# A change to a kernel

A Trainium2 kernel in raw Bass. Each change is traced through the code before it is run; then its result is given, and at the end why.

## The inputs

From the reference program:

~~~python
D_MODEL = 1024
BATCH = 1
SEQ = 512
DEPTH = 1
DEC_BATCH = 8
DEC_SEQ = 8
PAST_LEN = 2048
PAGE_SIZE = 128
HEAD_DIM = 64
A_WINDOWS = (128, 512, 2048)
A_DILATIONS = (1, 4, 16)
A_GROUPS = 3
A_HEADS_PER_GROUP = 4
A_HEADS = A_GROUPS * A_HEADS_PER_GROUP
A_OUT = A_HEADS_PER_GROUP * HEAD_DIM
B_HEADS = 8
B_OUT = B_HEADS * HEAD_DIM
Q_BLOCK = 128
ROPE_THETA = 10000.0
RMS_EPS = 1e-6
FORGET_BIAS = 2.0
N_EXPERT_GROUPS = 4
EXPERTS_PER_GROUP = 8
INNER_TOP_K = 2
EXPERT_HIDDEN = 256
IN_SPLITS = (A_HEADS * HEAD_DIM, A_HEADS * HEAD_DIM, A_HEADS * HEAD_DIM, B_OUT, B_OUT, B_OUT, B_HEADS, D_MODEL, D_MODEL)
IN_WIDTH = sum(IN_SPLITS)
kernel_name = 'hybrid_dilated_fox_hmoe_step'
~~~

The reference program's inputs, by name, type and shape:

~~~text
x_prompt: float32 [1, 512, 1024]
x_sample: float32 [8, 8, 1024]
cache_a1_kv: float32 [1, 8, 128, 2, 4, 64]
cache_a2_kv: float32 [1, 8, 512, 2, 4, 64]
cache_a3_kv: float32 [1, 8, 2048, 2, 4, 64]
cache_b_k: float32 [1, 160, 128, 8, 64]
cache_b_v: float32 [1, 160, 128, 8, 64]
cache_b_logf: float32 [1, 160, 128, 8]
page_table: int32 [8, 16]
c_prompt: float32 [1, 1024]
c_sample: float32 [8, 1024]
w_ada: float32 [1, 1024, 6144]
b_ada: float32 [1, 6144]
g_pre_mix: float32 [1, 1024]
g_post_mix: float32 [1, 1024]
g_pre_ffn: float32 [1, 1024]
g_post_ffn: float32 [1, 1024]
w_in: float32 [1, 1024, 5896]
b_f: float32 [1, 8]
w_pa: float32 [1, 256, 1024]
w_pb: float32 [1, 512, 1024]
w_o: float32 [1, 1024, 1024]
w_router_group: float32 [1, 1024, 4]
b_router_group: float32 [1, 4]
w_router_expert: float32 [1, 4, 1024, 8]
b_router_expert: float32 [1, 4, 8]
w_exp_gate: float32 [1, 4, 8, 1024, 256]
w_exp_up: float32 [1, 4, 8, 1024, 256]
w_exp_down: float32 [1, 4, 8, 256, 1024]
~~~

## The kernel

This version passes the check below. Parts that the changes do not touch are left out, as marked.

~~~python
import numpy as np
import concourse.bass as bass
from concourse import mybir
from concourse.alu_op_type import AluOpType as ALU
from contextlib import ExitStack
F32 = mybir.dt.float32
I32 = mybir.dt.int32
U32 = mybir.dt.uint32
ACT = mybir.ActivationFunctionType
AX = mybir.AxisListType.X
ds = bass.ds
P = 128
D = 1024
KD = D // P
SEQ, NSEQ, DEC = 512, 8, 8
NS = NSEQ * DEC
NT = SEQ + NS
TILES = SEQ // P + 1
ROWS = [P] * (TILES - 1) + [NS]
PAST, PAGE = 2048, 128
PAGES = PAST // PAGE
POOL = 5 * NSEQ * PAGES // 4
HD = 64
GROUPS, AH, BH = 3, 4, 8
AW, BW = GROUPS * AH * HD, BH * HD
QA, KA, VA = 0, AW, 2 * AW
# ... lines 27 to 29 left out
CH = 8
# ... lines 31 to 33 left out
EPS = 1e-6
SCALE = HD ** -0.5
NEG = -1e30
WIN = (128, 512, 2048)
DIL = (1, 4, 16)
BUFROWS = [min(w, PAST) for w in WIN]
NG, NE, TOPK, HID = 4, 8, 2, 256
EXPERTS = NG * NE
SLOTS = 64
OVER = NT * TOPK // SLOTS
BLOCKS = EXPERTS + OVER
EXPERT_W = (2 * HID * D + HID * D) // P
W_SLOTS = 4
RING = 6
# ... lines 48 to 53 left out
class Link:
    def __init__(self, eng, sem):
        self.eng, self.sem, self.n, self.loop = eng, sem, 0, 0
    def __call__(self, ins):
        self.n += 1
        ins.then_inc(self.sem, 1)
        self.eng.wait_ge(self.sem, self.loop + self.n)
class Memory:
    def slot(self, u):
        return self.w[:, u * EXPERT_W:(u + 1) * EXPERT_W]
    def weights(self, b):
        return (self.slot(0), self.slot(2), self.slot(3), self.slot(1), self.turned[:, 0:EXPERT_W],
                self.mods[:, :, :].rearrange("p a n -> p (a n)"))[b % RING]
def build(nc, I, O):
    with ExitStack() as ctx:
        m = Memory()
        m.sb = lambda name, shape, dt=F32: ctx.enter_context(nc.sbuf_tensor(name, shape, dt))
# ... lines 71 to 75 left out
        m.mp, m.ms = m.mods[:, 0:3, :], m.mods[0:NS, 3:6, :]
        m.turned = m.sb("turned", [P, (KD + 6) * NT])
        by_chunk = m.turned[:, :].rearrange("p (k n) -> p k n", n=NT)
# ... lines 79 to 85 stand in the diff
        m.k_in = [ctx.enter_context(nc.semaphore(f"k_in{b}")) for b in range(KV_RING)]
        m.win_in = [ctx.enter_context(nc.semaphore(f"window_v_in{b}")) for b in range(KV_RING)]
        m.wp_in = [ctx.enter_context(nc.semaphore(f"w_p{q}")) for q in range(4)]
        with ExitStack() as attn:
            sa = lambda name, shape, dt=F32: attn.enter_context(nc.sbuf_tensor(name, shape, dt))
# ... lines 91 to 97 left out
            with ExitStack() as proj:
                sp_ = lambda name, shape, dt=F32: proj.enter_context(nc.sbuf_tensor(name, shape, dt))
                m.logf = sp_("logf", [P, TILES, BH])
                m.st = sp_("silu_cond", [P, KD, 32])
                phase_a(nc, I, O, m)
                phase_b(nc, I, O, m)
            phase_c(nc, I, O, m)
# ... lines 105 to 112 stand in the diff
        phase_d(nc, I, O, m)
        phase_e(nc, I, O, m)
        phase_f(nc, I, O, m)
def constants():
    half = HD // 2
# ... lines 118 to 120 left out
    pos[SEQ:NT] = PAST + np.tile(np.arange(DEC), NSEQ)
# ... lines 122 to 125 left out
    cls, blk = q // 32, q % 32
# ... lines 127 to 135 left out
    row = np.arange(P)
# ... lines 137 to 146 left out
    pg, col = np.arange(P)[:, None], np.arange(P)[None, :]
    before = ((pg // PAGES == col // PAGES) & (pg < col)).astype(np.float32)
# ... lines 149 to 164 left out
def scale_of(m, i, slot):
    return m.mp[:, slot, :] if i < TILES - 1 else m.ms[:, slot, :]
# ... lines 167 to 180 left out
def phase_a(nc, I, O, m):
    with ExitStack() as ctx:
        sb = lambda name, shape, dt=F32: ctx.enter_context(nc.sbuf_tensor(name, shape, dt))
        used = []
        def sem(name):
            used.append(ctx.enter_context(nc.semaphore("a_" + name)))
            return used[-1]
        RING = 2
# ... lines 189 to 201 left out
        sq = m.qkv[:, :, D:2 * D]
        t1 = brow[:, :, :].rearrange("p a n -> p (a n)")[:, 0:AW].rearrange("p (h e) -> p h e", e=HD // 2)
        t2 = brow[:, :, :].rearrange("p a n -> p (a n)")[:, AW:2 * AW].rearrange("p (h e) -> p h e", e=HD // 2)
        con, cond, bias_in, rope_in = [sem(n) for n in ("const", "cond", "bias", "rope")]
        row_in = [sem(f"rows{i}") for i in range(TILES)]
        piece_in = [sem(f"ada_in{u}") for u in range(4)]
        chunk_in = [sem(f"chunk{b}") for b in range(RING)]
        silu, ada, mod_out, mod_t, gain_t, gain_ok, cols_ok = [sem(n) for n in (
# ... lines 210 to 217 stand in the diff
        lg_in, lg_exp, lg_ln = sem("lg_in"), sem("lg_exp"), sem("lg_ln")
        block = ctx.enter_context(nc.Block(no_gpsimd_drain=True))
        last = TILES - 1
        assert CH == NSEQ
# ... lines 222 to 226 left out
        def _(sp):
# ... lines 228 to 241 left out
            for s in range(CH):
                if s < RING:
                    sp.wait_ge(ada, KD - 2 + 2 * s)
                else:
                    sp.wait_ge(proj, TILES * (s - RING + 1))
                sp.dma_start(ring[s % RING][:, 0:KD * CW], I["w_qkv"][s]).then_inc(chunk_in[s % RING], 16)
# ... lines 248 to 257 stand in the diff
                pe.wait_ge(piece_in[k % 4], 16 * (k // 4 + 1))
                for j in range(ADA_A):
                    mm = nc.tensor.matmul(m.banks[7][32 * j:32 * j + 32, :], st[:, k, :], piece_buf[k % 4][:, j, :], start=k == 0, stop=k == KD - 1)
                mm.then_inc(ada, 1)
            def turn_rows(i):
                pe.wait_ge(normed, i + 1)
                for b in range(2):
# ... lines 265 to 269 left out
                    mm.then_inc(turned, 1)
            pe.wait_ge(silu, 2)
# ... lines 272 to 300 left out
        def _(act):
# ... lines 302 to 314 left out
            for i in range(TILES):
                act.wait_ge(row_in[i], 16)
                nc.scalar.activation(sq[0:ROWS[i], i, :], x[0:ROWS[i], i, :], ACT.Square,
                                     accum_out=ssq[0:ROWS[i], 0, i:i + 1]).then_inc(sum_sq, 1)
# ... lines 319 to 321 left out
            for i in range(TILES):
                act.wait_ge(turned, 2 * i + 2)
                nc.scalar.activation(m.hT[:, 4:8, i * P:i * P + ROWS[i]],
                                     T(i, 1)[:, :].rearrange("p (k r) -> p k r", r=P)[:, :, 0:ROWS[i]], ACT.Copy).then_inc(hT_a, 1)
# ... lines 326 to 331 left out
            with act.Fori(0, CH) as c:
                for i in range(1, TILES, 2):
                    act.wait_ge(proj, c * TILES + i + 1)
                    nc.scalar.activation(m.qkv[:, i, ds(c * CW, CW)], m.banks[i][:, 0:CW], ACT.Copy).then_inc(out_a, 1)
            act.wait_ge(lg_in, 1)
            own(nc.scalar.activation(lt[:, 2, :], lt[:, 1, :], ACT.Exp, scale=-1.0))
# ... lines 338 to 344 stand in the diff
                z = m.qkv[0:ROWS[i], i, part * AW:(part + 1) * AW].rearrange("p (h e) -> p h e", e=HD // 2)
                if n % 2 == 0:
                    pool.wait_ge(out_d, 3 * (ROPE_AFTER + 1))
# ... lines 348 to 352 left out
                nc.gpsimd.tensor_tensor(t2[0:ROWS[i]], z, sin, ALU.mult).then_inc(sin_part, 1)
# ... lines 354 to 444 left out
def phase_b(nc, I, O, m):
    with ExitStack() as ctx:
        sb = lambda name, shape, dt=F32: ctx.enter_context(nc.sbuf_tensor(name, shape, dt))
        def sem(name):
            m.finished.append(ctx.enter_context(nc.semaphore("b_" + name)))
            return m.finished[-1]
# ... lines 451 to 456 left out
        for n, (kind, p, i) in enumerate(JOBS):
# ... lines 458 to 478 left out
        both = sb("bias_or_qk", [P, BH * SEQ + 4 * SEQ])
# ... lines 480 to 495 left out
        S = lambda e, b: m.banks[2 * (e % 2) + b]
        PT = lambda b: m.banks[4 + b]
        OUT, ADA_BANK = m.banks[6], m.banks[7]
        mask_in, tri_in, stored, v_kept, v_in, zero = [sem(n) for n in ("masks", "tri", "stored", "v_kept", "v_far", "zeroed")]
# ... lines 500 to 502 left out
        turned, turn_a, turn_d = sem("turned"), sem("turn_act"), sem("turn_dve")
# ... lines 504 to 535 left out
        def _(sp):
# ... lines 537 to 544 left out
            def kept(g, part):
                keep, col = min(WIN[g], SEQ) // P, (KA, VA)[part]
# ... lines 547 to 738 left out
        def _(act):
# ... lines 740 to 764 left out
            def outputs(n):
# ... lines 766 to 769 left out
                elif kind == "a":
# ... lines 771 to 774 left out
                    for b in range(2):
                        nc.scalar.activation(nat[n % 2][:, HD * b:HD * (b + 1)], OUT[:, HD * b:HD * (b + 1)], ACT.Copy,
                                             scale=den[:, 1, n, b:b + 1]).then_inc(nat_out, 1)
# ... lines 778 to 840 left out
            def normed(n):
                dve.wait_ge(ex, 2 * n + 2)
                V.reciprocal(den[:, 1, n, :], den[:, 0, n, :]).then_inc(rd, 1)
                if JOBS[n][0] == "b":
                    dve.wait_ge(rd, n + 1)
                    for b in range(2):
                        s = ring[:, n % 3, b, 0:width(n)]
                        ins = V.tensor_scalar(s, s, den[:, 1, n, b:b + 1], None, ALU.mult)
                    ins.then_inc(nrm, 1)
# ... lines 850 to 900 left out
def phase_c(nc, I, O, m):
    RINGS = KV_RING
    R = P
# ... lines 904 to 914 left out
        kind, n = UNITS[u]
# ... lines 916 to 922 left out
    for u, (kind, n) in enumerate(UNITS):
# ... lines 924 to 952 left out
    with ExitStack() as ctx:
        sb = lambda name, shape, dt=F32: ctx.enter_context(nc.sbuf_tensor(name, shape, dt))
        sem = lambda name: ctx.enter_context(nc.semaphore("c_" + name))
# ... lines 956 to 958 left out
        bias = sb("bias", [R, PAST])
# ... lines 960 to 985 left out
        off = pt[:, 3, BH:2 * BH]
# ... lines 987 to 999 left out
        turned, kt_d, kt_a, scored, new_scored, s_out = [sem(n) for n in ("turned", "t_dve", "t_act", "scored", "new_scored", "score_out")]
# ... lines 1001 to 1007 left out
        S = lambda u, c: m.banks[4 + chunk_at[(u, c)] % 2]
# ... lines 1009 to 1069 left out
        def _(pool):
            nc.gpsimd.memset(ones, 1.0).then_inc(ones_ok, 1)
            pool.wait_ge(pcol_in, 16)
            pool.indirect_dma_start(out=lf, out_offset=None, in_=I["cache_b_logf"],
                                    in_offset=bass.IndirectOffsetOnAxis(ap=pt_col[:, 0:1], axis=0)).then_inc(lf_in, 16)
# ... lines 1075 to 1079 left out
            for k in range(N):
# ... lines 1081 to 1085 left out
                for j, s in enumerate(seqs(u)):
                    for y in range(2):
                        page = s * PAGES + 2 * g + y
                        pool.indirect_dma_start(out=vr[k % RINGS][2 * j + y], out_offset=None, in_=value_rows,
                                                in_offset=bass.IndirectOffsetOnAxis(ap=v_row[:, page:page + 1], axis=0)).then_inc(page_in[k % RINGS], 16)
# ... lines 1091 to 1093 left out
        def _(pe):
# ... lines 1095 to 1223 left out
            def gate_sums(n):
                x, half = n // 2, n % 2
# ... lines 1226 to 1270 left out
        def _(act):
# ... lines 1272 to 1281 left out
            def keep_gates(n):
                x, half = n // 2, n % 2
# ... lines 1284 to 1301 left out
            for t in range(T_END):
# ... lines 1303 to 1317 left out
                if t < N and t + 1 == base[STEPS[t][0] + 1]:
# ... lines 1319 to 1323 left out
                    nc.scalar.activation(sc[:, u % 2, 0:w], sc[:, u % 2, 0:w], ACT.Exp, bias=nm[:, u % 2:u % 2 + 1],
                                         accum_out=dn[:, u % 2, 0:1]).then_inc(ex, 1)
# ... lines 1326 to 1422 left out
def phase_d(nc, I, O, m):
    with ExitStack() as ctx:
        sb = lambda name, shape, dt=F32: ctx.enter_context(nc.sbuf_tensor(name, shape, dt))
        sem = lambda name: ctx.enter_context(nc.semaphore("d_" + name))
# ... lines 1427 to 1430 left out
        LAST = TILES - 1
        wp = m.slot(0).rearrange("p (k n) -> p k n", n=D)
        wo_first = m.slot(1).rearrange("p (k n) -> p k n", n=D)
        wo_rest = m.turned[:, KD * NT:KD * NT + (KD - KEEP) * D].rearrange("p (k n) -> p k n", n=D)
        tmp = m.slot(3)[:, 0:4 * HALF].rearrange("p (u b n) -> p u b n", u=2, b=2)
        GB = 5
# ... lines 1437 to 1443 stand in the diff
        br = sb("b_router", [P, LW])
        ss = sb("sums", [P, TILES, 8])
        eps = sb("eps", [P, 1])
# ... lines 1447 to 1456 left out
        tok = sb("row_numbers", [P, TILES])
# ... lines 1458 to 1466 left out
        at_slot = junk[:, 0:TOPK * TILES * SLOTS].rearrange("p (c i s) -> p c i s", c=TOPK, i=TILES)
        picked = row[:, 0:TOPK * TILES * EXPERTS].rearrange("p (c i e) -> p c i e", c=TOPK, i=TILES)
        at_block = row[:, 320:320 + TOPK * TILES * BLOCKS].rearrange("p (c i b) -> p c i b", c=TOPK, i=TILES)
        past = junk[:, 900:900 + TOPK * TILES * MORE].rearrange("p (x k) -> p x k", k=MORE)
        OWN = OVER // 3
# ... lines 1472 to 1477 stand in the diff
        h2_out = [sem(f"h2_out{b}") for b in range(2)]
        sig, y_pe, y_out, mixed = [sem(n) for n in ("sigmoid", "merge", "merge_read", "mixed")]
        wo_pe, rs, wo_out, x_ok, h_ok = [sem(n) for n in ("w_o_sums", "rstd", "w_o_read", "residual", "h2")]
        t_pe, t_d, t_a, lg_pe, lg_out, filled = [sem(n) for n in ("turned", "t_dve", "t_act", "logits", "logits_out", "filled")]
        ex_in, ex_out, oh_ok, rank_pe, at_ok, tab_pe = [sem(n) for n in ("exp_in", "exp_out", "onehots", "ranks", "positions", "table")]
        dve_own, act_own = sem("dve_own"), sem("act_own")
        block = ctx.enter_context(nc.Block(no_gpsimd_drain=True))
# ... lines 1485 to 1536 left out
        def _(pe):
# ... lines 1538 to 1602 left out
            for i in range(LAST - 1, TILES):
                nc.tensor.matmul(ranks(i), ones, cum[:, i - LAST + 1, :], start=True, stop=False)
                nc.tensor.matmul(ranks(i), strict, oh[:, 2, i, :], start=False, stop=True)
            nc.tensor.matmul(ranks(TILES), ones, cum[:, 1, :], start=True, stop=False)
            nc.tensor.matmul(ranks(TILES), ones, oh[:, 2, LAST, :], start=False, stop=True).then_inc(rank_pe, 1)
# ... lines 1608 to 1615 stand in the diff
            own = Link(act, act_own)
            def squares_of(i):
                rows = slice(0, ROWS[i])
                for h in range(2):
                    act.wait_ge(wo_pe, 2 * i + h + 1)
                    own(nc.scalar.activation(junk[rows, 0:512], m.banks[4 + 2 * (i % 2) + h][rows, :], ACT.Square, scale=1.0 / 32,
                                             accum_out=ss[rows, i, h:h + 1]))
                own(nc.scalar.activation(ss[rows, i, 2:3], ss[rows, i, 0:1], ACT.Identity, bias=eps[rows, :]))
                own(nc.scalar.activation(ss[rows, i, 3:4], ss[rows, i, 1:2], ACT.Ln, bias=ss[rows, i, 2:3]))
                nc.scalar.activation(ss[rows, i, 4:5], ss[rows, i, 3:4], ACT.Exp, scale=-0.5).then_inc(rs, 1)
            def squares_of_sum(i):
# ... lines 1627 to 1630 left out
                nc.scalar.activation(ss[rows, i, 7:8], ss[rows, i, 6:7], ACT.Exp, scale=-0.5).then_inc(rs, 1)
# ... lines 1632 to 1637 left out
            def softmaxes(batch, tiles):
# ... lines 1639 to 1641 left out
                nc.scalar.activation(f[:, 1, tiles], f[:, 0, tiles], ACT.Exp).then_inc(ex_out, 1)
# ... lines 1643 to 1647 left out
            act.wait_ge(filled, 1)
            for i in range(TILES):
# ... lines 1650 to 1653 left out
                if i == LAST - 1:
                    softmaxes(0, slice(0, LAST - 1))
            turned_out(LAST)
            softmaxes(1, slice(LAST - 1, TILES))
# ... lines 1658 to 1663 stand in the diff
            nc.gpsimd.memset(lg[:, :, NG:8], NEG).then_inc(filled, 1)
        @block.vector
        def _(dve):
            own = Link(dve, dve_own)
            V = nc.vector
            def merged(v):
                c, half = v // 2, v % 2
                dve.wait_ge(y_out, 2 * v + 2)
                V.tensor_tensor(mixT[:, c, half * HALF:(half + 1) * HALF], tmp[:, v % 2, 0, :], tmp[:, v % 2, 1, :], ALU.add).then_inc(mixed, 1)
            for v in range(2 * KD):
                c, half = v // 2, v % 2
# ... lines 1675 to 1678 left out
                for b in range(2):
                    V.tensor_tensor(tmp[:, v % 2, b, :], m.banks[2 * (v % 2) + b][:, 0:HALF], gb[:, c % GB, b, half * HALF:(half + 1) * HALF],
                                    ALU.mult).then_inc(y_out, 1)
                if v:
                    merged(v - 1)
            merged(2 * KD - 1)
            dve.wait_ge(x_in, 16 * TILES)
# ... lines 1686 to 1691 stand in the diff
                dve.wait_ge(rs, 2 * i + 1)
                for h in range(2):
                    c = slice(h * 512, h * 512 + 512)
                    V.scalar_tensor_tensor(row[rows, c], m.banks[4 + 2 * (i % 2) + h][rows, :], ss[rows, i, 4:5],
                                           scale_of(m, i, 0)[rows, c], ALU.mult, ALU.mult).then_inc(wo_out, 1)
                dve.wait_ge(wo_out, 2 * i + 2)
                V.tensor_tensor(m.x1[rows, i, :], m.x1[rows, i, :], row[rows, :], ALU.add).then_inc(x_ok, 1)
            def modulated(i):
                rows = slice(0, ROWS[i])
                dve.wait_ge(x_ok, i + 1)
                dve.wait_ge(rs, 2 * i + 2)
# ... lines 1703 to 1705 left out
                V.tensor_tensor(hrow[rows, i % 2, :], hrow[rows, i % 2, :], scale_of(m, i, 1)[rows], ALU.add).then_inc(h_ok, 1)
# ... lines 1707 to 1787 left out
            n_e, more, upto = (cnt[:, k, :] for k in range(3))
            rank, at0, q, blk, slot = (g[:, k, :, :] for k in (0, 2, 3, 4, 5))
            e = g[:, 1, :, :]
            flat = lambda x: x.rearrange("p c i -> p (c i)")
# ... lines 1792 to 1811 left out
            own(V.scalar_tensor_tensor(flat(blk), flat(q), 1.0, flat(blk), ALU.min, ALU.mult))
            own(V.tensor_tensor(flat(blk), flat(blk), flat(e), ALU.add))
            wide = lambda x, w: x.unsqueeze(2).to_broadcast([P, TOPK * TILES, w])
            V.tensor_tensor(at_slot.rearrange("p c i s -> p (c i) s"), iota[:].unsqueeze(1).to_broadcast([P, TOPK * TILES, SLOTS]),
                            wide(flat(slot), SLOTS), ALU.is_equal)
# ... lines 1817 to 1879 stand in the diff
            at_least(pe, s["tT_dve"], b)
            at_least(pe, s["tT_act"], b)
            nc.tensor.transpose(m.banks[7][:, 0:P], m.ident[:, :], m.ident[:, :])
            for k in range(KD):
                mm = nc.tensor.transpose(m.banks[k // 4][:, (k % 4) * SLOTS:(k % 4 + 1) * SLOTS], hg[:, p, k * P:(k + 1) * P],
                                         m.ident[0:SLOTS, 0:SLOTS])
            mm.then_inc(s["turned"], 1)
        def gate_up(pe, s, t, arrived):
            b, p, u = t.n, t.p, t.u
            pe.wait_ge(s["tT_dve"], b + 1)
            pe.wait_ge(s["tT_act"], b + 1)
            pe.wait_ge(arrived, t.round * 16 + 16)
            at_least(pe, s["act"], t.two_back)
            for k in range(KD):
                for x in range(2):
                    mm = nc.tensor.matmul(m.banks[2 + p][x * SLOTS:(x + 1) * SLOTS, 0:HID], hgT[:, k, :],
                                          m.weights(u)[:, (2 * k + x) * HID:(2 * k + x + 1) * HID], start=k == 0, stop=k == KD - 1)
            mm.then_inc(s["gu"], 1)
# ... lines 1898 to 1901 left out
            nc.tensor.transpose(m.banks[4][:, 0:P], ac[:, p, 1, :], m.ident[:, :]).then_inc(s["act_turned"], 1)
        def down(pe, s, t):
# ... lines 1904 to 1912 left out
        def rows_out(eng, copy, s, t, x, name):
# ... lines 1914 to 1916 left out
            copy(hgT[:, 4 * x:4 * x + 4, :], m.banks[x][:, 0:4 * SLOTS].rearrange("p (k r) -> p k r", r=SLOTS)).then_inc(s[name], 1)
        def act_silu(s, act, t):
            b, p = t.n, t.p
            act.wait_ge(s["gu"], b + 1)
            at_least(act, s["act"], t.two_back)
            nc.scalar.activation(ac[:, p, 0, :], m.banks[2 + p][:, 0:P], ACT.Silu).then_inc(s["silu"], 1)
        def act_mul(s, dve, t):
            b, p = t.n, t.p
            dve.wait_ge(s["silu"], b + 1)
            at_least(dve, s["act_turned"], t.two_back)
            nc.vector.tensor_tensor(ac[:, p, 1, :], m.banks[2 + p][:, P:2 * P], ac[:, p, 0, :], ALU.mult).then_inc(s["act"], 1)
        def actT_out(s, dve, t):
            b = t.n
            dve.wait_ge(s["act_turned"], b + 1)
            at_least(dve, s["down"], b)
            nc.vector.tensor_copy(acT[:, :, :].rearrange("p k r -> p (k r)"), m.banks[4][:, 0:HID // P * SLOTS]).then_inc(s["actT"], 1)
# ... lines 1933 to 2031 stand in the diff
        @block.scalar
        def _(act):
            copy = lambda o, i: nc.scalar.activation(o, i, ACT.Copy)
            def step(t, before, third):
                if before:
                    act_silu(S, act, before)
                if t:
# ... lines 2039 to 2048 stand in the diff
            further(act, body)
        @block.vector
        def _(dve):
            copy = lambda o, i: nc.vector.tensor_copy(o, i)
            def step(t, before, third):
                if third:
                    actT_out(S, dve, third)
                if t:
# ... lines 2057 to 2065 stand in the diff
            further(dve, body)
def phase_f(nc, I, O, m):
    with ExitStack() as ctx:
        sb = lambda name, shape, dt=F32: ctx.enter_context(nc.sbuf_tensor(name, shape, dt))
# ... lines 2070 to 2079 stand in the diff
            for i in range(TILES):
                sp.wait_ge(done, i + 1)
                dst = O["y_prompt"][i * P:(i + 1) * P, :] if i < TILES - 1 else O["y_sample"]
                sp.dma_start(dst, m.x1[0:ROWS[i], i, :]).then_inc(stored, 16)
            sp.wait_ge(stored, 16 * TILES)
# ... lines 2085 to 2128 stand in the diff
    a = {k: np.asarray(v) for k, v in inputs.items()}
    c = np.ascontiguousarray
    def tiles(w, parts):
# ... lines 2132 to 2136 left out
    w_in = a["w_in"][0]
    gates = w_in[:, QKV:]
    weg, weu, wed = (a[n][0].reshape(EXPERTS, *a[n].shape[-2:]) for n in ("w_exp_gate", "w_exp_up", "w_exp_down"))
    gu = np.stack([weg.reshape(EXPERTS, KD, P, 2, HID // 2), weu.reshape(EXPERTS, KD, P, 2, HID // 2)], axis=4)
    gu = gu.transpose(0, 2, 1, 3, 4, 5).reshape(EXPERTS, P, -1)
    down = wed.reshape(EXPERTS, HID // P, P, D).transpose(0, 2, 1, 3).reshape(EXPERTS, P, -1)
    ins = {
        "x_prompt": a["x_prompt"][0], "x_sample": a["x_sample"].reshape(NS, D),
        "cond": cond.reshape(32, KD, P).transpose(2, 1, 0),
        "w_ada": tiles(a["w_ada"][0], ADA),
        "b_ada": a["b_ada"][0].reshape(ADA // 4, 4, 512).transpose(1, 0, 2),
        "w_qkv": tiles(w_in[:, :QKV], CH), "w_gates": tiles(gates, 4), "b_f": a["b_f"][0],
# ... lines 2149 to 2169 left out
    arrays, I, O = {}, {}, {}
    for name, arr in ins.items():
        arrays["in_" + name] = arr = c(arr)
        I[name] = nc.dram_tensor("in_" + name, arr.shape, mybir.dt.from_np(arr.dtype), kind="ExternalInput").ap()
# ... lines 2174 to 2177 left out
    got = {name: r["out_" + name] for name in outs}
# ... lines 2179 to 2188 left out
~~~

## The check

Each version is built for the chip and then run in the instruction-level simulator with its race detector on. The run must end, and the outputs must be finite and agree with the reference within bounds. A version can fail by a data race, a semaphore race, a deadlock, NaN or inf, wrong values, a read of memory that it has not written, or a refusal by the build. The simulator fills memory that was never written with NaN and refuses most reads of bytes that still belong to an earlier tile. The race detector takes semaphore waits and drains, with what follows from them, as order. Queue order serves between TensorE's matmuls and transposes, except in the row-tile case below; on another engine it does not order a compute instruction's write after an earlier compute instruction's read, whatever the distance. It also counts as data races, when nothing orders them, two engines on one PSUM bank and 32-partition quadrant, reads included; two matmuls from different row tiles of one tiling mode into one bank and quadrant; and two Pool instructions in which different Q7 cores both read or both write the same 16 partitions, the cores being counted from each operand's start partition. A wait on an engine's compute instruction covers its earlier compute instructions. Most reads of SBUF or PSUM bytes last written under another tensor's name are refused, padding included.

## Change 1, to the kernel above

~~~diff
--- before.py
+++ after.py
@@ -79,7 +79,7 @@
         m.hT, m.oaT, m.obT = by_chunk[:, 0:KD, :], by_chunk[:, KD:KD + 2, :], by_chunk[:, KD + 2:KD + 6, :]
         m.banks = [ctx.enter_context(nc.psum_tensor(f"bank{b}", [P, 512], F32)) for b in range(8)]
         m.h2 = nc.dram_tensor("h2", (NT, D), F32, kind="Internal").ap()
-        m.y = nc.dram_tensor("y", (BLOCKS * SLOTS, D), F32, kind="Internal").ap()
+        m.y = nc.dram_tensor("y", (2 * TOPK * NT, D // 2), F32, kind="Internal").ap()
         m.gates = nc.dram_tensor("gates", (2 * D // P, P, NT), F32, kind="Internal").ap()
         m.terms = nc.dram_tensor("terms", (1 + NSEQ, 4 * D), F32, kind="Internal").ap()
         m.s_keep = ctx.enter_context(nc.semaphore("window_copied"))
@@ -105,8 +105,10 @@
         m.w_in = [ctx.enter_context(nc.semaphore(f"w_expert_in{u}")) for u in range(RING)]
         m.x1 = m.sb("x1", [P, TILES, D])
         m.wt = m.sb("weights", [P, TILES, TOPK])
-        m.posy = m.sb("y_rows", [P, TILES, TOPK], I32)
         m.tab = m.sb("slot_rows", [SLOTS, BLOCKS], I32)
+        m.dest = m.sb("slot_dest", [P, BLOCKS], I32)
+        m.hrow = m.sb("h2_rows", [P, 2, D])
+        m.picked = [ctx.enter_context(nc.semaphore(f"picked{i}")) for i in range(TILES)]
         m.gate2_in = ctx.enter_context(nc.semaphore("gate2_in"))
         m.ownf = m.sb("owner_f", [1, OVER + 1])
         m.owni = m.sb("owner", [1, OVER + 1], I32)
@@ -210,8 +212,6 @@
             "silu", "ada", "mod_out", "mod_turned", "gain_turned", "gain_cols", "mod_cols")]
         sum_sq, rstd, normed, turned, hT_d, hT_a, mod_d, mod_a = [sem(n) for n in (
             "sum_sq", "rstd", "normed", "turned", "hT_dve", "hT_act", "modulated_dve", "modulated_act")]
-        zeros, y_fill = sem("zeros"), sem("y_fill")
-        zero_rows = m.obT[0:SLOTS, :, :].rearrange("p a n -> p (a n)")[:, 0:D]
         proj, out_d, out_a = sem("proj"), sem("proj_dve"), sem("proj_act")
         dve_own, act_own, sin_part, cos_part, pool_half, dve_half = [sem(n) for n in (
             "dve_own", "act_own", "sin_part", "cos_part", "pool_half", "dve_half")]
@@ -248,10 +248,6 @@
                 for g in range(GROUPS):
                     keep = BUFROWS[g] - DEC
                     sp.dma_start(O[f"a{g + 1}_sample"][s, 0:keep, :], I[f"cache_a{g + 1}"][s, DEC:DEC + keep, :]).then_inc(m.s_keep, 16)
-                sp.wait_ge(zeros, 1)
-                for j in range(s * OVER // CH, (s + 1) * OVER // CH):
-                    sp.dma_start(m.y[(EXPERTS + j) * SLOTS:(EXPERTS + j + 1) * SLOTS, :], zero_rows).then_inc(y_fill, 16)
-            sp.wait_ge(y_fill, 16 * OVER)
         @block.tensor
         def _(pe):
             def ada_piece(k):
@@ -338,7 +334,6 @@
             nc.scalar.activation(lt[:, 3, :], lt[:, 2, :], ACT.Ln, bias=1.0).then_inc(lg_ln, 1)
         @block.gpsimd
         def _(pool):
-            nc.gpsimd.memset(zero_rows, 0.0).then_inc(zeros, 1)
             pool.wait_ge(rope_in, 32)
             for n in range(2 * TILES):
                 i, part = n // 2, n % 2
@@ -1437,7 +1432,7 @@
         gb = m.slot(2)[:, 0:GB * 2 * NT].rearrange("p (u b n) -> p u b n", u=GB, b=2)
         mixT = m.hT
         row = sb("mix_row", [P, D])
-        hrow = sb("h2_rows", [P, 2, D])
+        hrow = m.hrow
         junk = sb("squares", [P, D])
         h2T = sb("h2_t", [P, 2, KD, P])
         wr = sb("w_router", [P, KD, LW])
@@ -1472,6 +1467,9 @@
         assert 3 * OWN == OVER and OWN * EXPERTS <= 192
         own32 = row[0:1, 820:820 + OWN * EXPERTS].rearrange("p (j e) -> p j e", e=EXPERTS)
         steps = sb("steps", [P, MORE])
+        place = sb("row_places", [P, TOPK, TILES])
+        half_of = sb("row_half", [P, 1])
+        work = sb("table_work", [P, 4, BLOCKS])
         wp_in = m.wp_in
         g_in = [sem(f"gates{b}") for b in range(GB)]
         wo_in, x_in, con_in, term_in, rank_in = [sem(n) for n in ("w_o", "rows", "const", "terms", "rank_consts")]
@@ -1608,8 +1606,9 @@
             pe.wait_ge(at_ok, 1)
             for c in range(TOPK):
                 for i in range(TILES):
-                    mm = nc.tensor.matmul(m.banks[2][0:SLOTS, 0:BLOCKS], at_slot[:, c, i, :], at_block[:, c, i, :],
-                                          start=c + i == 0, stop=c == TOPK - 1 and i == LAST)
+                    for half in range(2):
+                        mm = nc.tensor.matmul(m.banks[2][half * SLOTS:(half + 1) * SLOTS, 0:BLOCKS], at_slot[:, c, i, :], at_block[:, c, i, :],
+                                              start=c + i == 0, stop=c == TOPK - 1 and i == LAST)
             mm.then_inc(tab_pe, 1)
         @block.scalar
         def _(act):
@@ -1658,6 +1657,8 @@
             act.wait_ge(ex_out, 4)
         @block.gpsimd
         def _(pool):
+            nc.gpsimd.memset(half_of[0:SLOTS, :], 0.0)
+            nc.gpsimd.memset(half_of[SLOTS:P, :], 1.0)
             nc.gpsimd.memset(lg[:], 0.0)
             nc.gpsimd.memset(eps[:], EPS).then_inc(filled, 1)
             pool.wait_ge(filled, 1)
@@ -1686,6 +1687,8 @@
             dve.wait_ge(term_in, 16 * (1 + NSEQ))
             dve.wait_ge(con_in, 16 * CONST)
             dve.wait_ge(filled, 2)
+            for c in range(TOPK):
+                V.tensor_scalar(place[:, c, :], tok[:], float(1 + c * NT), None, ALU.add)
             own(V.tensor_scalar(steps[:], iota[:, 1:1 + MORE], float(SLOTS), None, ALU.mult))
             def residual(i):
                 rows = slice(0, ROWS[i])
@@ -1817,63 +1820,64 @@
             own(V.tensor_tensor(at_block.rearrange("p c i b -> p (c i) b"), iota[:, 0:BLOCKS].unsqueeze(1).to_broadcast([P, TOPK * TILES, BLOCKS]),
                                 wide(flat(blk), BLOCKS), ALU.is_equal))
             for c in range(TOPK):
-                ins = V.tensor_tensor(at_block[:, c], at_block[:, c], tok[:].unsqueeze(2).to_broadcast([P, TILES, BLOCKS]), ALU.mult)
+                ins = V.tensor_tensor(at_block[:, c], at_block[:, c], place[:, c, :].unsqueeze(2).to_broadcast([P, TILES, BLOCKS]), ALU.mult)
             ins.then_inc(at_ok, 1)
-            own(V.scalar_tensor_tensor(flat(rank), flat(blk), float(SLOTS), flat(slot), ALU.mult, ALU.add))
-            for c in range(TOPK):
-                ins = V.tensor_copy(m.posy[:, :, c:c + 1].rearrange("p i a -> p (i a)"), rank[:, c, :])
-            own(ins)
+            found, s = m.banks[2], slice(0, SLOTS)
             dve.wait_ge(tab_pe, 1)
-            own(V.tensor_copy(m.tab[:], m.banks[2][0:SLOTS, 0:BLOCKS]))
+            V.tensor_scalar(work[s, 0, :], found[s, 0:BLOCKS], NT + 0.5, -float(NT), ALU.is_gt, ALU.mult)
+            own(V.tensor_scalar(work[:, 1, :], found[:, 0:BLOCKS], 0.5, 8192.0, ALU.is_lt, ALU.mult))
+            own(V.scalar_tensor_tensor(work[:, 2, :], found[:, 0:BLOCKS], -1.0, work[:, 1, :], ALU.add, ALU.add))
+            V.tensor_scalar(work[:, 3, :], work[:, 2, :], 2.0, half_of[:], ALU.mult, ALU.add)
+            own(V.tensor_tensor(work[s, 0, :], work[s, 0, :], work[s, 2, :], ALU.add))
+            V.tensor_copy(m.tab[:], work[s, 0, :])
+            own(V.tensor_copy(m.dest[:], work[:, 3, :]))
             shares(1, LAST - 1, TILES)
             for j in range(0, OVER, OWN):
                 own(V.tensor_tensor(own32, upto[0:1, :].unsqueeze(1).to_broadcast([1, OWN, EXPERTS]),
                                     later[:, j:j + OWN].unsqueeze(2).to_broadcast([1, OWN, EXPERTS]), ALU.is_le))
                 own(V.tensor_reduce(m.ownf[:, j:j + OWN], own32, AX, ALU.add))
             own(V.tensor_scalar(m.ownf[:, 0:OVER], m.ownf[:, 0:OVER], float(EXPERTS - 1), None, ALU.min))
-            own(V.tensor_scalar(m.ownf[:, OVER:OVER + 1], upto[0:1, EXPERTS - 1:EXPERTS], -float(EXPERTS), None, ALU.add))
+            own(V.tensor_scalar(m.ownf[:, OVER:OVER + 1], upto[0:1, EXPERTS - 1:EXPERTS], -float(EXPERTS + 1), 0.0, ALU.add, ALU.max))
             own(V.tensor_copy(m.owni[:], m.ownf[:]))
 def phase_e(nc, I, O, m):
     with ExitStack() as ctx:
         sb = lambda name, shape, dt=F32: ctx.enter_context(nc.sbuf_tensor(name, shape, dt))
         sem = lambda name: ctx.enter_context(nc.semaphore("e_" + name))
         DOWN = 2 * HID * KD
-        tab = m.tab
-        idx = sb("row_now", [SLOTS, 2, 1], I32)
-        pad = sb("unread", [SLOTS, 1, 1], I32)
-        hg = sb("rows", [SLOTS, 2, D])
+        MAIN = EXPERTS + 1
+        hg = m.hrow[0:SLOTS]
         hgT = sb("rows_t", [P, KD, SLOTS])
         ac = sb("act", [P, 2, 2, HID // 2])
         acT = sb("act_t", [P, HID // P, SLOTS])
         assert 2 * SLOTS == P and HID == 2 * P
         y = sb("y_buf", [P, 2, D // 2])
+        got = m.w[:, 0:TOPK * TILES * D].rearrange("p (c i n) -> p c i n", c=TOPK, i=TILES)
+        now = sb("row_now", [SLOTS, 1], I32)
+        dest_now = sb("dest_now", [P, 1], I32)
+        pad = sb("unread", [P, 1], I32)
         def sems(tag):
-            names = ("idx", "gathered0", "gathered1", "turned", "tT_dve", "tT_act", "gu", "silu", "act", "act_turned", "actT", "down", "y_act", "stored0", "stored1")
+            names = ("gathered0", "gathered1", "turned", "tT_dve", "tT_act", "gu", "silu", "act", "act_turned", "actT", "down", "y_act", "stored0", "stored1")
             return {n: sem(tag + n) for n in names}
         S, X = sems("main_"), sems("more_")
-        win = m.w_in
-        xw = sem("more_w")
+        more_w, more_idx = sem("more_w"), sem("more_idx")
         block = ctx.enter_context(nc.Block(no_gpsimd_drain=True))
         def at_least(eng, s, value):
             if not isinstance(value, int) or value > 0:
                 eng.wait_ge(s, value)
-        class Turn:
-            def __init__(self, i, off):
-                self.n, self.p, self.u = i * RING + off, off % 2, off % RING
-                self.two_back = i * RING + off - 1
-                self.half, self.round = i * (RING // 2) + off // 2, i + off // RING
-        class Single:
+        class Main:
+            def __init__(self, b):
+                self.n, self.p, self.u, self.two_back = b, b % 2, b % RING, b - 1
+                self.half, self.round = b // 2, b // RING
+        class More:
             def __init__(self, j):
                 self.n = self.half = self.round = self.two_back = j
-                self.p, self.u = 0, (EXPERTS - RING) % RING
-        def gather(pool, s, t, col):
-            b, p = t.n, t.p
-            at_least(pool, s["turned"], t.two_back)
-            nc.gpsimd.tensor_copy(idx[:, p, :], tab[:, ds(col, 1)]).then_inc(s["idx"], 1)
-            pool.wait_ge(s["idx"], 2 * b + 1)
-            nc.gpsimd.tensor_tensor(pad[:, 0, :], tab[:, 0:1], tab[:, 0:1], ALU.add).then_inc(s["idx"], 1)
-            pool.indirect_dma_start(out=hg[:, p, :], out_offset=None, in_=m.h2,
-                                    in_offset=bass.IndirectOffsetOnAxis(ap=idx[:, p, :], axis=0)).then_inc(s[f"gathered{p}"], 16)
+                self.p, self.u = 0, EXPERTS % RING
+        def gather(pool, s, p, at):
+            pool.indirect_dma_start(out=hg[:, p, :], out_offset=None, in_=m.h2, in_offset=bass.IndirectOffsetOnAxis(ap=at, axis=0),
+                                    bounds_check=NT - 1, oob_is_err=False).then_inc(s[f"gathered{p}"], 16)
+        def scatter(pool, s, p, at):
+            pool.indirect_dma_start(out=m.y, out_offset=bass.IndirectOffsetOnAxis(ap=at, axis=0), in_=y[:, p, :], in_offset=None,
+                                    bounds_check=2 * TOPK * NT - 1, oob_is_err=False).then_inc(s[f"stored{p}"], 16)
         def turn(pe, s, t):
             b, p = t.n, t.p
             pe.wait_ge(s[f"gathered{p}"], t.half * 16 + 16)
@@ -1933,99 +1937,81 @@
         def y_out(s, act, t):
             b, p = t.n, t.p
             act.wait_ge(s["down"], b + 1)
-            at_least(act, s[f"stored{p}"], t.half * 32)
+            at_least(act, s[f"stored{p}"], t.half * 16)
             nc.scalar.activation(y[:, p, :], m.banks[5 + p][:, :], ACT.Copy).then_inc(s["y_act"], 1)
-        def store(sp, s, t, row):
-            b, p = t.n, t.p
-            sp.wait_ge(s["y_act"], b + 1)
-            for x in range(2):
-                sp.dma_start(m.y[ds(row * SLOTS, SLOTS), x * 512:(x + 1) * 512], y[x * SLOTS:(x + 1) * SLOTS, p, :]).then_inc(s[f"stored{p}"], 16)
-        def pipeline(eng, step):
-            def at(i, off):
-                step(*(Turn(i, off - d) if not isinstance(i, int) or 0 <= off - d < EXPERTS else None for d in range(3)))
-            for u in range(RING):
-                at(0, u)
-            with eng.Fori(1, EXPERTS // RING) as i:
-                for u in range(RING):
-                    at(i, u)
-            for b in range(EXPERTS // RING * RING, EXPERTS + 2):
-                at(0, b)
-        def further(eng, body, after=None):
-            n = eng.value_load(m.owni[0:1, OVER:OVER + 1], min_val=0, max_val=OVER)
+        def pipeline(step):
+            for n in range(MAIN + 2):
+                step(*(Main(n - d) if 0 <= n - d < MAIN else None for d in range(3)))
+        def further(eng, body):
+            n = eng.value_load(m.owni[0:1, OVER:OVER + 1], min_val=0, max_val=OVER - 2)
             with eng.If(n > 0):
                 with eng.Fori(0, n) as j:
                     body(j)
-                if after:
-                    after(n)
-        def further_in(sp, j):
-            e = sp.value_load(m.owni[0:1, ds(j, 1)], min_val=0, max_val=EXPERTS - 1)
-            sp.dma_start(m.weights(EXPERTS - RING), I["w_exp"][ds(e, 1)].rearrange("a p n -> (a p) n")).then_inc(xw, 16)
+        def owner_in(sp, j, b, arrived):
+            e = sp.value_load(m.owni[0:1, j], min_val=0, max_val=EXPERTS - 1)
+            sp.dma_start(m.weights(b), I["w_exp"][ds(e, 1)].rearrange("a p n -> (a p) n")).then_inc(arrived, 16)
         @block.sync
         def _(sp):
-            with sp.Fori(0, (EXPERTS - RING) // RING) as i:
-                for u in range(RING):
-                    t = Turn(i, u)
-                    sp.wait_ge(S["down"], t.n + 1)
-                    sp.dma_start(m.weights(u), I["w_exp"][ds(t.n + RING, 1)].rearrange("a p n -> (a p) n")).then_inc(win[u], 16)
-                    store(sp, S, t, t.n)
-            for b in range((EXPERTS - RING) // RING * RING, EXPERTS - RING):
-                t = Turn(0, b)
-                sp.wait_ge(S["down"], b + 1)
-                sp.dma_start(m.weights(b), I["w_exp"][b + RING]).then_inc(win[t.u], 16)
-                store(sp, S, t, b)
-            n = sp.value_load(m.owni[0:1, OVER:OVER + 1], min_val=0, max_val=OVER)
-            sp.wait_ge(S["down"], EXPERTS - RING + 1)
-            with sp.If(n > 0):
-                further_in(sp, 0)
-            for b in range(EXPERTS - RING, EXPERTS):
-                store(sp, S, Turn(0, b), b)
+            for b in range(RING, MAIN):
+                sp.wait_ge(S["down"], b - RING + 1)
+                if b < EXPERTS:
+                    sp.dma_start(m.weights(b), I["w_exp"][b]).then_inc(m.w_in[b % RING], 16)
+                else:
+                    owner_in(sp, slice(0, 1), b, m.w_in[b % RING])
             sp.wait_ge(S["down"], EXPERTS)
             sp.dma_start(m.mp[:, 0, :], m.terms[0, 3 * D:4 * D].partition_broadcast(P)).then_inc(m.gate2_in, 16)
             for s in range(NSEQ):
                 sp.dma_start(m.ms[s * DEC:(s + 1) * DEC, 0, :], m.terms[1 + s, 3 * D:4 * D].partition_broadcast(DEC)).then_inc(m.gate2_in, 16)
-            sp.wait_ge(S["stored0"], 32 * EXPERTS // 2)
-            sp.wait_ge(S["stored1"], 32 * EXPERTS // 2)
-            with sp.If(n > 0):
-                store(sp, X, Single(0), EXPERTS)
-            with sp.If(n > 1):
-                with sp.Fori(1, n) as j:
-                    sp.wait_ge(X["down"], j)
-                    further_in(sp, j)
-                    store(sp, X, Single(j), j + EXPERTS)
+            for p in range(2):
+                sp.wait_ge(S[f"stored{p}"], 16 * ((MAIN + 1 - p) // 2))
+            def body(j):
+                owner_in(sp, ds(j + 1, 1), EXPERTS, more_w)
+                sp.wait_ge(X["stored0"], j * 16 + 16)
+            further(sp, body)
+            by_row = m.y.rearrange("(c t h) n -> t c (h n)", c=TOPK, h=2)
+            for i in range(TILES):
+                sp.dma_start(got[0:ROWS[i], :, i, :], by_row[i * P:i * P + ROWS[i]]).then_inc(m.picked[i], 16)
         @block.gpsimd
         def _(pool):
-            for u in range(RING):
-                gather(pool, S, Turn(0, u), u)
-            with pool.Fori(1, EXPERTS // RING) as i:
-                for u in range(RING):
-                    gather(pool, S, Turn(i, u), i * RING + u)
-            for b in range(EXPERTS // RING * RING, EXPERTS):
-                gather(pool, S, Turn(0, b), b)
-            pool.wait_ge(S["turned"], EXPERTS)
-            pool.wait_ge(S["idx"], 2 * EXPERTS)
+            LATER = 4
+            for n in range(MAIN + LATER):
+                if n < MAIN:
+                    at_least(pool, S["turned"], n - 1)
+                    gather(pool, S, n % 2, m.tab[:, n:n + 1])
+                if n >= LATER:
+                    b = n - LATER
+                    pool.wait_ge(S["y_act"], b + 1)
+                    scatter(pool, S, b % 2, m.dest[:, b:b + 1])
+            for p in range(2):
+                pool.wait_ge(S[f"stored{p}"], 16 * ((MAIN + 1 - p) // 2))
             def body(j):
-                at_least(pool, X["stored0"], j * 32)
-                gather(pool, X, Single(j), j + EXPERTS)
-                pool.wait_ge(X["idx"], j * 2 + 2)
+                nc.gpsimd.tensor_copy(now[:], m.tab[:, ds(j + MAIN, 1)]).then_inc(more_idx, 1)
+                nc.gpsimd.tensor_copy(dest_now[:], m.dest[:, ds(j + MAIN, 1)]).then_inc(more_idx, 1)
+                pool.wait_ge(more_idx, j * 3 + 2)
+                nc.gpsimd.tensor_tensor(pad[:], m.dest[:, 0:1], m.dest[:, 0:1], ALU.add).then_inc(more_idx, 1)
+                pool.wait_ge(more_idx, j * 3 + 3)
+                gather(pool, X, 0, now[:])
                 pool.wait_ge(X["gathered0"], j * 16 + 16)
-            further(pool, body, lambda n: pool.wait_ge(X["stored0"], n * 32))
+                pool.wait_ge(X["y_act"], j + 1)
+                scatter(pool, X, 0, dest_now[:])
+                pool.wait_ge(X["stored0"], j * 16 + 16)
+            further(pool, body)
         @block.tensor
         def _(pe):
             def step(t, before, third):
                 if before:
-                    gate_up(pe, S, before, win[before.u])
+                    gate_up(pe, S, before, m.w_in[before.u])
                 if third:
                     turn_act(pe, S, third)
                 if t:
                     turn(pe, S, t)
                 if third:
                     down(pe, S, third)
-            pipeline(pe, step)
+            pipeline(step)
             def body(j):
-                t = Single(j)
-                at_least(pe, X["stored0"], j * 32)
+                t = More(j)
                 turn(pe, X, t)
-                gate_up(pe, X, t, xw)
+                gate_up(pe, X, t, more_w)
                 turn_act(pe, X, t)
                 down(pe, X, t)
             further(pe, body)
@@ -2039,10 +2025,11 @@
                     rows_out(act, copy, S, t, 1, "tT_act")
                 if third:
                     y_out(S, act, third)
-            pipeline(act, step)
-            act.wait_ge(S["stored0"], 32 * EXPERTS // 2)
+            pipeline(step)
+            for p in range(2):
+                act.wait_ge(S[f"stored{p}"], 16 * ((MAIN + 1 - p) // 2))
             def body(j):
-                t = Single(j)
+                t = More(j)
                 rows_out(act, copy, X, t, 1, "tT_act")
                 act_silu(X, act, t)
                 y_out(X, act, t)
@@ -2057,9 +2044,9 @@
                     rows_out(dve, copy, S, t, 0, "tT_dve")
                 if before:
                     act_mul(S, dve, before)
-            pipeline(dve, step)
+            pipeline(step)
             def body(j):
-                t = Single(j)
+                t = More(j)
                 rows_out(dve, copy, X, t, 0, "tT_dve")
                 act_mul(X, dve, t)
                 actT_out(X, dve, t)
@@ -2070,10 +2057,10 @@
         sem = lambda name: ctx.enter_context(nc.semaphore("f_" + name))
         got = m.w[:, 0:TOPK * TILES * D].rearrange("p (c i n) -> p c i n", c=TOPK, i=TILES)
         junk = sb("f_squares", [P, D])
-        ss = sb("f_sums", [P, 4, TILES])
-        summed, sq, rq, rs, done, stored, dve_own, act_own = [sem(n) for n in (
-            "summed", "squares", "mean", "rstd", "rows_done", "stored", "dve_own", "act_own")]
-        each = [sem(f"picked{i}") for i in range(TILES)]
+        ss = sb("f_sums", [P, 3, TILES])
+        eps = sb("f_eps", [P, 1])
+        filled, weighed, summed, rs, scaled, done, stored, act_own = [sem(n) for n in (
+            "filled", "weighed", "summed", "rstd", "scaled", "rows_done", "stored", "act_own")]
         block = ctx.enter_context(nc.Block(no_gpsimd_drain=True))
         @block.sync
         def _(sp):
@@ -2085,44 +2072,49 @@
             sp.wait_ge(m.s_keep, 16 * GROUPS * NSEQ)
         @block.gpsimd
         def _(pool):
+            nc.gpsimd.memset(eps[:], EPS).then_inc(filled, 1)
             for i in range(TILES):
-                for c in range(TOPK):
-                    pool.indirect_dma_start(out=got[0:ROWS[i], c, i, :], out_offset=None, in_=m.y,
-                                            in_offset=bass.IndirectOffsetOnAxis(ap=m.posy[0:ROWS[i], i, c:c + 1], axis=0)).then_inc(each[i], 16)
+                r = slice(0, ROWS[i])
+                pool.wait_ge(scaled, i + 1)
+                nc.gpsimd.tensor_tensor(m.x1[r, i, :], m.x1[r, i, :], got[r, 0, i, :], ALU.add).then_inc(done, 1)
         @block.scalar
         def _(act):
             own = Link(act, act_own)
             nc.scalar.preload_act_table_set("natural_log_exp_and_others")
-            for i in range(TILES):
+            def weighted(i):
+                r = slice(0, ROWS[i])
+                act.wait_ge(m.picked[i], 16)
+                nc.scalar.activation(got[r, 0, i, :], got[r, 0, i, :], ACT.Copy, scale=m.wt[r, i, 0:1]).then_inc(weighed, 1)
+            def root(i):
                 r = slice(0, ROWS[i])
                 act.wait_ge(summed, i + 1)
-                own(nc.scalar.activation(junk[r, :], got[r, 0, i, :], ACT.Square, accum_out=ss[r, 0, i:i + 1]))
-                act.sem_inc(sq, 1)
-                act.wait_ge(rq, i + 1)
-                own(nc.scalar.activation(ss[r, 2, i:i + 1], ss[r, 1, i:i + 1], ACT.Ln))
-                nc.scalar.activation(ss[r, 3, i:i + 1], ss[r, 2, i:i + 1], ACT.Exp, scale=-0.5).then_inc(rs, 1)
+                own(nc.scalar.activation(junk[r, :], got[r, 0, i, :], ACT.Square, scale=1.0 / 32, accum_out=ss[r, 0, i:i + 1]))
+                own(nc.scalar.activation(ss[r, 1, i:i + 1], ss[r, 0, i:i + 1], ACT.Ln, bias=eps[r, :]))
+                nc.scalar.activation(ss[r, 2, i:i + 1], ss[r, 1, i:i + 1], ACT.Exp, scale=-0.5).then_inc(rs, 1)
+            act.wait_ge(filled, 1)
+            weighted(0)
+            for i in range(TILES):
+                if i + 1 < TILES:
+                    weighted(i + 1)
+                root(i)
         @block.vector
         def _(dve):
-            own = Link(dve, dve_own)
             dve.wait_ge(m.gate2_in, 16 * (1 + NSEQ))
-            def finish(i):
+            def sums(i):
+                r = slice(0, ROWS[i])
+                dve.wait_ge(weighed, i + 1)
+                nc.vector.scalar_tensor_tensor(got[r, 0, i, :], got[r, 1, i, :], m.wt[r, i, 1:2], got[r, 0, i, :],
+                                               ALU.mult, ALU.add).then_inc(summed, 1)
+            def normed(i):
                 r = slice(0, ROWS[i])
                 dve.wait_ge(rs, i + 1)
-                own(nc.vector.scalar_tensor_tensor(got[r, 0, i, :], got[r, 0, i, :], ss[r, 3, i:i + 1], scale_of(m, i, 0)[r],
-                                                   ALU.mult, ALU.mult))
-                nc.vector.tensor_tensor(m.x1[r, i, :], m.x1[r, i, :], got[r, 0, i, :], ALU.add).then_inc(done, 1)
-            for i in range(TILES + 1):
-                if i < TILES:
-                    r = slice(0, ROWS[i])
-                    dve.wait_ge(each[i], 16 * TOPK)
-                    own(nc.vector.tensor_scalar(got[r, 0, i, :], got[r, 0, i, :], m.wt[r, i, 0:1], None, ALU.mult))
-                    nc.vector.scalar_tensor_tensor(got[r, 0, i, :], got[r, 1, i, :], m.wt[r, i, 1:2], got[r, 0, i, :],
-                                                   ALU.mult, ALU.add).then_inc(summed, 1)
-                if i >= 1:
-                    finish(i - 1)
-                if i < TILES:
-                    dve.wait_ge(sq, i + 1)
-                    nc.vector.tensor_scalar(ss[r, 1, i:i + 1], ss[r, 0, i:i + 1], 1.0 / D, EPS, ALU.mult, ALU.add).then_inc(rq, 1)
+                nc.vector.scalar_tensor_tensor(got[r, 0, i, :], got[r, 0, i, :], ss[r, 2, i:i + 1], scale_of(m, i, 0)[r],
+                                               ALU.mult, ALU.mult).then_inc(scaled, 1)
+            sums(0)
+            for i in range(TILES):
+                if i + 1 < TILES:
+                    sums(i + 1)
+                normed(i)
 def kernel(**inputs):
     import concourse.bacc as bacc
     from concourse.bass_utils import run_bass_kernel_spmd as run
~~~

### Trace

1. Hunks in order.
- `m.y` becomes (2304, 512), half-rows indexed (c, t, h).
- `m.posy` goes; `m.dest` [128, 50], `m.hrow` and `m.picked` arrive. OVER = 576·2/64 = 18, BLOCKS = 50.
- Phase a loses `zeros`, `y_fill`, the `zero_rows` memset and the fill DMAs.
- Phase d: `hrow = m.hrow`; new `place`, `half_of`, `work`; table matmuls into both halves of bank 2; `m.tab` and `m.dest` formed from `found`; the extra count becomes max(upto − 33, 0).
- Phase e: unrolled `Main` pipeline of MAIN = 33 blocks; indirect `gather` and `scatter` with bounds; `stored` counts 16 per block; `hg` lies in `m.hrow`; SP loads `got` at the end.
- Phase f: work split over ACT, DVE and Pool; new `eps`, `filled`, `weighed`, `scaled`.

2. Phase a. The removed waits are `zeros` and `y_fill`, both tied to the fill. Does `y` still need it? Every (c, t, h) row is scattered once if every token choice gets a slot, so the final read finds written rows.

3. Table matmuls. Half 0 covers quadrants 0-1 of bank 2, half 1 quadrants 2-3, each with `start=c + i == 0`. The Trainium skill, PSUM — Partial Sum Buffer, states that a first matmul clears bits only in the quadrants it writes, so the two groups do not disturb each other. Both operands start at partition 0, one row tile. `tab_pe` sits on the last matmul.

4. `place` and `half_of`. `place` is written before `own(...steps...)`, whose wait covers it. It follows `con_in`; the loading of `tok` is left out. `half_of` has two memsets on partitions 0-63 (cores 0-3) and 64-127 (cores 4-7), followed by full-width memsets on other tensors. The DVE waits `filled` ≥ 2, which covers them.

5. Table arithmetic. `found` = t+1 for c=0, t+577 for c=1, 0 when empty.
- c=0, t=575: 576 is not above 576.5; work2 = 575; tab 575; dest 1150+h.
- c=1, t=0: 577; work0 = −576, work2 = 576; tab 0; dest 1152+h, matching `(c t h)`.
- Empty: work2 = 8191; tab 8191 > 575; dest 16382+h > 2303; both skipped.
Each read follows an `own` that covers its writer: work0 through the `own` on work1, work3 through the `own` on the add. Padding rows of tile 4: the lines keeping them out of `at_block` are left out; formerly `tok` weighted them, now `place` does.

6. Skipped gathers. Empty slots leave `hg` rows untouched; are those bytes written? `hg = m.hrow[0:SLOTS]`, and `modulated(i)` writes `hrow[rows, i % 2, :]` for tiles 0-4, so rows 0-63 of both halves hold finite data under the same name. Their results go to skipped destinations.

7. Gather order. Gather n waits `turned` ≥ n−1, so turn n−2 has read `hg[:, n % 2]`. `turn` waits `gathered{p}` ≥ 16·(n//2)+16. Gather n+2 needs turn n, which itself waited, so one DMA is in flight per semaphore.

8. Scatter lag, `LATER = 4`: a cycle? Pool iteration n: wait `turned` ≥ n−1, gather n, wait `y_act` ≥ n−3, scatter n−4. ACT step m: silu(m−1), rows_out(m), y_out(m−2). y_out(b) waits `stored{p}` ≥ 16·(b//2), which is scatter b−2, issued in Pool iteration b+2.
- Iteration b+2 needs `turned` ≥ b+1, turn b, in PE step b.
- PE step b holds gate_up(b−1), turn_act(b−2), turn(b), down(b−2). turn(b) needs gather b and `tT_act` ≥ b, rows_out(b−1) in ACT step b−1, after y_out(b−4) of step b−2.
- y_out(b−4) needs scatter b−6, iteration b−2: earlier.
- Iteration b+2 also needs `y_act` ≥ b−1, y_out(b−2) in ACT step b, behind rows_out(b), which needs turn b and gate_up(b−1), ahead of it in PE step b; y_out(b−2) needs iteration b.
Every chain descends. b=2: y_out(2) needs scatter 0, iteration 4, needing turn 2 and y_out(0): met. Last: y_out(32) needs scatter 30, iteration 34, needing `y_act` ≥ 31. Scatters 31 and 32 follow in iterations 35 and 36.

9. `stored` totals. p=0: blocks 0,2,…,32 are 17 = 34//2; p=1: 16 = 33//2. Scatter b+2 waits y_out(b+2), which waited for scatter b, so one is in flight per semaphore and the overwrite of `y[:, p]` is ordered. Different scatters target distinct rows of `m.y` by data; two can be in flight, and whether the detector tracks the rows or the whole tensor is not stated.

10. Weights. SP loads b = 6…32 after `down` ≥ b−5. Block 32 has u = 2, round 5, and waits 96: blocks 2, 8, 14, 20, 26, 32 give six loads. It takes owner 0's weights. With no overflow, `ownf` is capped at 31 and all slots are empty, which is harmless. The gate-2 DMA overwrites `mods`, ring slot 5, last used by block 29; `down` ≥ 32 covers it. Block 32 reads slot(3), not `mods`.

11. Extra loop. Trip j handles column 33+j with owner j+1; the count upto − 33 agrees with the old count minus one. The bound `OVER - 2` = 16 allows 17 overflow blocks; 18 would need 1152 rows beyond a first full block, which is impossible.
- `owner_in` at j=0 overwrites `weights(32)` after `stored0` ≥ 272, hence after down(32). At j>0 it follows `X["stored0"]` ≥ 16j.
- Pool: `now` and `dest_now` are rewritten after `gathered0` and `stored0` of the previous trip. `more_idx` counts 2 then 3 per trip. The copies into `now` (partitions 0-63) and `dest_now` map the same cores to the same partitions.
- PE lost `at_least(X["stored0"])`; `turn` waits `gathered0`, issued after the Pool's `stored0` wait, so the order is inherited.

12. `got` in `m.w`: 2·5·1024 = 10240 elements against EXPERT_W = 6144, so slots 0 and 1. SP writes it after all main `stored` totals and the extra loop's waits, so all weight reads and scatters are done. `by_row` is [576, 2, 1024]; `got[0:rows, :, i, :]` is [rows, 2, 1024]. These five DMAs are not awaited in phase e; phase f waits `m.picked[i]`, allocated outside both phases.

13. Phase f. ACT: weighted(i) after `picked`; DVE sums(i) after `weighed`, inheriting `picked` for `got[r, 1]`. root(i) waits `summed`; scale 1/32 squared gives 1/1024 = 1/D; `eps` follows `filled`. normed(i) overwrites `got[r, 0, i]` after `rs`, which covers the Square. `junk` rewrites follow `own`. Order: weighted 0, 1, root 0; sums 0, 1, normed 0; no cycle. The Pool adds after `scaled`; SP stores after `done`. All Pool operands are SBUF at partition 0.

14. Space. `hrow` moves rather than grows; phase d gains under 1 KiB; phase e swaps `hg` for `hrow`. `y_act`, `done` and `scaled` each have one incrementing engine.

15. Weighing. No printed line gives a certain fault. The riskiest new access is the skipped gather into `hg`, closed by the `hrow` writes in `modulated`; next is the scatter out of `y[:, p, :]`, closed by `at_least(act, s[f"stored{p}"], t.half * 16)`. Open points are the unseen padding mask and the treatment of concurrent scatters. The version is expected to pass.

Verdict before the run: it passes the check (chance of passing: 66 in 100).

### Result

The version failed with a data race.

~~~text
RaceCondition: Serialization hazard (Pool instruction with Q7 core 0 writing SBUF partitions 64-79 then Pool instruction with Q7 core 4 writing SBUF partitions 64-79): the earlier instruction is Pool instruction #182 and engine Pool is only synchronized with Pool instructions through #44 when the current instruction issues; two Q7 cores both reading, or both writing, the same 16 SBUF partitions at the same time can corrupt data and hang the Pool engine (seen on trn2 hardware). Make the Pool engine wait for the earlier instruction's completion before it issues the current one.
Earlier instruction:
I-9167 :  PL Memset out=[dt.float32@row_half_set+64:[[1, 64], [1, 1]]] mode=Const constant=1065353216 
Current instruction:
I-9168 :  PL Memset out=[dt.float32@logits_set:[[200, 128], [1, 200]]] mode=Const constant=0 
~~~

## Trying a fix

The message names two Pool memsets in phase d. The earlier, #182, is `nc.gpsimd.memset(half_of[SLOTS:P], ...)`, 64 partitions from 64 (`row_half_set+64`). Cores are counted from the operand's start partition, so core 0 writes 64-79 there. The current one, `nc.gpsimd.memset(lg[:], 0.0)`, starts at 0, so its core 4 writes 64-79. Pool is synchronized with Pool only through #44, and no wait stands between the two. The added `half_of[SLOTS:P, :]` line set it off; step 4 of the trace gave it cores 4-7. A repair must start every such memset at partition 0, or wait for the shifted one. Filling all of `half_of` with 1.0 and zeroing its lower half after the existing `filled` wait does the first and needs no new semaphore. The other Pool compute operands of the change that are printed start at partition 0.

~~~diff
--- before.py
+++ after.py
@@ -1658,9 +1658,9 @@
         @block.gpsimd
         def _(pool):
-            nc.gpsimd.memset(half_of[0:SLOTS, :], 0.0)
-            nc.gpsimd.memset(half_of[SLOTS:P, :], 1.0)
+            nc.gpsimd.memset(half_of[:], 1.0)
             nc.gpsimd.memset(lg[:], 0.0)
             nc.gpsimd.memset(eps[:], EPS).then_inc(filled, 1)
             pool.wait_ge(filled, 1)
+            nc.gpsimd.memset(half_of[0:SLOTS, :], 0.0)
             nc.gpsimd.memset(lg[:, :, NG:8], NEG).then_inc(filled, 1)
         @block.vector
~~~

All five memsets now start at partition 0, so each core keeps its own 16 partitions. `pool.wait_ge(filled, 1)` covers the full fill of `half_of` before its lower half is rewritten. The DVE's wait for `filled` at 2 covers that rewrite, and the counts stay as they were. No space is added. What remains is a hidden second fault: the unseen padding mask behind `place`, or two scatters into `m.y` in flight. Passing is more likely than not. Chance of passing: 68 in 100.

The patched version passed the check.

The run confirms that the reported pair was the fault and that no second one hid behind it; the patched version was not run on a chip. The patch cures it and keeps every part of the change; only the lower-half memset now stands behind the existing `filled` wait. "A repair must start every such memset at partition 0, or wait" is too narrow: forming `half_of` on the Vector engine would also serve. No other printed place needs mending.

## Why change 1 failed

The rule that decides the case comes from the check's description and the message: Q7 cores are counted from each operand's start partition, and two different cores may not both read, or both write, the same 16 partitions without a wait or an explicit drain between them, even in different tensors. In the kernel before the change, the `lg` memset stood first and every printed Pool memset of that block started at partition 0, so the cores matched.

The message says such a pair can corrupt data and hang Pool, seen on trn2 hardware. The Trainium skill, GPSIMD Engine Reference, agrees that consecutive Pool instructions are no barrier between cores. On a chip the patched version was not run.

The trace in hindsight. Step 4 went wrong: "`half_of` has two memsets on partitions 0-63 (cores 0-3) and 64-127 (cores 4-7), followed by full-width memsets on other tensors." It took a fixed core map and let the different tensors end the question. Numbering the cores of `half_of[SLOTS:P, :]` from its own start partition, and comparing them with those of the memset directly below, would have shown the clash. The step's `filled` ≥ 2 orders the Vector reader, not the Pool pair.

Step 11 reaches a right bound by a wrong reason: 18 overflow blocks need more than 18 · 64 = 1152 rows in all, which is more than the 1152 choices, not 1152 rows beyond a first full block. Step 15's "No printed line gives a certain fault" is false. The patched version passed, so the padding mask and the concurrent scatters that step 15 left open brought no failure in the check.

To carry over. When a change adds or moves a Pool compute instruction, or removes a wait between two of them, number the Q7 cores from each operand's own start partition. Compare every two Pool instructions with no explicit drain and no wait that covers the earlier one's completion between them, whatever tensors they touch: different cores must not both read, or both write, the same 16 partitions.
